# A change to a kernel

A Trainium2 kernel in Tile. Each change is traced through the code before it is run; then its result is given, and at the end why.

## The reference

~~~python
import numpy as np
def setup_inputs():
    m, k, n = 4096, 4096, 4096
    return {
        "a": np.random.randn(m, k).astype(np.float32),
        "b": np.random.randn(k, n).astype(np.float32),
        "alpha": np.float32(0.01),
    }
def reference(a: np.ndarray, b: np.ndarray, alpha: np.float32) -> np.ndarray:
    x = np.matmul(a, b)
    return np.where(x > 0, x, alpha * x)
import numpy as _np_drawn
_drawn = setup_inputs
def setup_inputs():
    _np_drawn.random.seed(242238721)
    return _drawn()
~~~

## The kernel

This version passes the check below. Parts that the changes do not touch are left out, as marked.

~~~python
from contextlib import ExitStack
import concourse.bass as bass
import concourse.tile as tile
from concourse import mybir
from concourse._compat import with_exitstack
from concourse.masks import make_identity
P = 128
DT = mybir.dt.float16
BF16 = mybir.dt.bfloat16
FP32 = mybir.dt.float32
U32 = mybir.dt.uint32
SQUARE = mybir.ActivationFunctionType.Square
I32 = mybir.dt.int32
ADD = mybir.AluOpType.add
SUB = mybir.AluOpType.subtract
MULT = mybir.AluOpType.mult
MAX = mybir.AluOpType.max
MIN = mybir.AluOpType.min
LE = mybir.AluOpType.is_le
GE = mybir.AluOpType.is_ge
X = mybir.AxisListType.X
XY = mybir.AxisListType.XY
KC = 8
KW = KC * P
KU = 4
RUNS = [2, 1]
NT = 512
MT = 4
RM = MT * P
TURNS = [[0], [0, 1], [1, 2, 3], [2, 3]]
CACHED = 2
LAST = 1
OTHERS = (0, 3)
KEPT_T = {CACHED: 1, 0: 2, 3: 2}
EVEN = 4.0
GREATEST = 1e7
LEAST = 1.0
@with_exitstack
def kernel_body(
    ctx: ExitStack,
    tc: tile.TileContext,
    a: bass.AP,
    b: bass.AP,
    alpha,
    out: bass.AP,
):
    nc = tc.nc
    M, K = a.shape
    K2, N = b.shape
    assert K == K2 == KU * KW
    alpha = float(alpha)
    G = M // (2 * RM)
    J = N // (2 * NT)
    small_pool = ctx.enter_context(tc.tile_pool(name="small", bufs=1))
    a_pool = ctx.enter_context(tc.tile_pool(name="ablk", bufs=2))
    x_pool = ctx.enter_context(tc.tile_pool(name="x", bufs=3))
    b_pool = ctx.enter_context(tc.tile_pool(name="bblk", bufs=2))
    a16_pool = ctx.enter_context(tc.tile_pool(name="a16", bufs=3))
    c_pool = ctx.enter_context(tc.tile_pool(name="c", bufs=2))
    dram_pool = ctx.enter_context(tc.tile_pool(name="kept", bufs=1, space=bass.MemoryType.DRAM))
    psum_pool = ctx.enter_context(tc.tile_pool(name="psum", bufs=1, space=bass.MemoryType.PSUM))
    ident = small_pool.tile([P, P], DT, name="ident")
    make_identity(nc, ident)
    ctx.enter_context(tc.manual_schedule())
    w = small_pool.tile([P, NT], DT, name="w")
    nc.vector.memset(w, 0.0)
    x = small_pool.tile([P, 8], FP32, name="x")
    nc.vector.memset(x, 0.0)
    b_two = [x_pool.tile([P, KC // 2, 2 * NT], FP32, name="b_in", tag="x") for _ in range(2)]
    b_in = [b_two[c // 4][:, c % 4, :] for c in range(KC)]
    a_in = x_pool.tile([P, MT, KW], FP32, name="a_in", tag="x")
    per = KC // RUNS[0]
    src = b[:per * P, :2 * NT].rearrange("(p c) n -> p c n", p=P)
    half = per * P // 2
    nc.sync.dma_start(a_in[:, 0, :half], a[:P, :half])
    nc.scalar.dma_start(a_in[:, 0, half:2 * half], a[:P, half:2 * half])
    nc.scalar.dma_start(b_in[0][:, :NT], src[:, 0, :NT])
    nc.sync.dma_start(b_in[0][:, NT:], src[:, 0, NT:])
    nc.scalar.activation(x, x, SQUARE)
    wp = psum_pool.tile([P, NT], FP32, name="wp", tag="ps3")
    for _ in range(11):
        nc.tensor.matmul(wp, w[:, :P], w, start=True, stop=True)
    at = {}
    bt = {}
    def new_a(g, h, u):
        if (g, h, u) not in at:
            tag = f"a{h + 1}{u // 2 + 1}"
            at[g, h, u] = a_pool.tile([P, KC // 2, RM, 2], DT, name=tag, tag=tag)
        return at[g, h, u]
    def new_b(j, u, nt):
        if (j, u, nt) not in bt:
            tag = f"b{u // 2 + 1}{nt + 1}"
            bt[j, u, nt] = b_pool.tile([P, KC, NT], DT, name=tag, tag=tag)
        return bt[j, u, nt]
    def load_a(row, k0, kw, tiles, to, dt=DT):
        kc = kw // P
        held = []
        def fetch():
            a16 = a16_pool.tile([P, 4 * tiles, kw // 4], dt, name="a16")
            for q in range(4):
                src = a[row:row + tiles * P, k0 + q * kw // 4:k0 + (q + 1) * kw // 4]
                nc.gpsimd.dma_start(a16[32 * q:32 * q + 32], src.rearrange("(g i) w -> i g w", i=32))
            held.append(a16)
        def turn(t0=0, t1=tiles):
            parts = to(t0, t1)
            n = kc // 2 // len(parts)
            src = (held[0][:, 4 * t0:4 * t1, :].rearrange("p g w -> p (g w)").bitcast(U32)
                   .rearrange("p (g j c) -> p g c j", j=32, c=kc // 2))
            for i, part in enumerate(parts):
                nc.vector.transpose(
                    part.rearrange("p c m e -> p c (m e)").bitcast(U32)
                    .rearrange("p c (g i) -> p g c i", i=32),
                    src[:, :, i * n:(i + 1) * n, :],
                )
        turn.held = held
        return fetch, turn
    def pieces_a(g, h, u, urgent=False):
        if u >= 2 or g:
            return [whole_half(g, h, mt, u // 2) for mt in range(MT) if u % 2 == 0]
        tiles = 2 * RUNS[u]
        kw = KW // RUNS[u]
        def piece(mt, tiles, r):
            def to(t0, t1):
                rows = slice((mt + t0) * P, (mt + t1) * P)
                return [new_a(g, h, u)[:, r * kw // P // 2:(r + 1) * kw // P // 2, rows, :]]
            row = ((g * 2 + h) * MT + mt) * P
            return load_a(row, u * KW + r * kw, kw, tiles, to)
# ... lines 128 to 131 left out
    def whole_half(g, h, mt, half):
        def to(t0, t1):
            rows = slice((mt + t0) * P, (mt + t1) * P)
            return [new_a(g, h, 2 * half + k)[:, :, rows, :] for k in range(2)]
        return load_a(((g * 2 + h) * MT + mt) * P, half * 2 * KW, 2 * KW, 1, to)
    def rows_of(mat, u, c, wide, whole):
        if u >= 2 or whole:
            per = 2 * KC
            k0 = u // 2 * 2 * KW
            c += u % 2 * KC
        else:
            per = KC // RUNS[u]
            k0 = u * KW + c // per * per * P
        return mat[k0:k0 + per * P, :].rearrange("(p c) n -> p c n", p=P)[:, c % per:c % per + wide, :]
    def b_rows(j, u, c, wide, nt=None, whole=False):
        n0 = j * 2 * NT + (nt or 0) * NT
        return rows_of(b[:, n0:n0 + (2 * NT if nt is None else NT)], u, c, wide, whole)
    def load_b(j, u, c, wide, nt):
        nc.gpsimd.dma_start(new_b(j, u, nt)[:, c:c + wide, :], b_rows(j, u, c, wide, nt))
    def place(g, h, mt, j, nt):
        row = ((g * 2 + h) * MT + mt) * P
        col = (j * 2 + nt) * NT
        return out[row:row + P, col:col + NT]
    def places(g, h, mt, j, nt):
        row = ((g * 2 + h) * MT + mt) * P
        col = (j * 2 + nt) * NT
        return out[row:row + 2 * P, col:col + NT].rearrange("(m p) n -> p m n", p=P)
    def plain(t):
        return t.rearrange("p c m e -> p (c m e)").rearrange("p (c m) -> p c m", c=KC)
    def a_cols(t, c, mt, is_plain=False):
        rows = slice(mt * P, (mt + 1) * P)
        return plain(t)[:, c, rows] if is_plain else t[:, c // 2, rows, c % 2]
    def new_bank(i):
        return psum_pool.tile([P, NT], FP32, name="ps", tag=f"ps{i}")
    stats = small_pool.tile([P, 3, 2, 16], FP32, name="stats")
# ... lines 167 to 169 left out
    class Measure:
        def __init__(self, which, parts, pairs, room=None):
            self.which, self.parts, self.pairs, self.room = which, parts, pairs, room
            self.held = []
        def place(self, n):
            if self.room is not None:
                return self.room[n] if isinstance(self.room, list) else self.room[:, n]
            return a16_pool.tile([P, 2048], BF16, name="sq", tag="a16")
        def square(self, n):
            to = self.place(n)
            nc.scalar.activation(to, self.parts[n], SQUARE)
            self.held.append(to)
        def begin(self):
            for n in range(3):
                self.square(n)
        def end(self):
            total, *more = self.held[:3]
            nc.vector.tensor_add(total, total, more[0])
            if len(self.held) == 3:
                self.square(3)
            nc.vector.tensor_add(total, total, more[1])
            nc.vector.tensor_add(total, total, self.held[3])
            fold(self.which, total, self.place(2), self.pairs)
    def fold(which, total, turned, pairs, weight=1.0):
        n = 1024
        nc.vector.tensor_add(total[:, :n], total[:, :n], total[:, n:2 * n])
        if not pairs:
            n = 512
            nc.vector.tensor_add(total[:, :n], total[:, :n], total[:, n:2 * n])
        nc.vector.transpose(turned[:, :n].bitcast(U32), total[:, :n].bitcast(U32))
        r = small_pool.tile([P, 16], FP32, name="r")
# ... lines 201 to 210 left out
    class MeasureFirst(Measure):
        def end(self):
            for pairs, n in ((False, 0), (True, 2)):
                if n:
                    self.square(3)
                total = self.held[n]
                nc.vector.tensor_add(total, total, self.held[n + 1])
                fold(self.which, total, self.held[n + 1], pairs, 2.0)
    def halves(t):
        t = t.rearrange("p x y -> p (x y)") if len(t.shape) == 3 else t.rearrange("p c m e -> p (c m e)")
        return [t[:, :2048], t[:, 2048:]]
    def mm(ps, h, u, mt, nt, c, first, last):
        nc.tensor.matmul(
            ps, a_cols(at[0, h, u], c, mt, (h, u) == (0, 0)), bt[0, u, nt][:, c, :],
            start=first, stop=last,
        )
# ... lines 227 to 235 left out
    for i, (_, h, u, _, _) in enumerate(steps):
        made = pieces_a(0, h, u, i == 1) if i else []
        more = []
        if u not in seen:
            more = [lambda u=u, c=c, nt=nt: load_b(0, u, c, 2, nt)
                    for c in range(0, KC, 2) for nt in range(2)]
# ... lines 242 to 249 left out
    def leaky(t):
        nc.vector.scalar_tensor_tensor(t, t, alpha, t, op0=MULT, op1=MAX if alpha <= 1 else MIN)
    def spill(t, h, mt, banks):
        for nt in range(2):
            kept = part[h][:, mt, nt * NT:(nt + 1) * NT]
            if t == 0:
                if nt:
                    nc.vector.tensor_copy(kept, banks[mt, nt])
                else:
                    nc.scalar.copy(kept, banks[mt, nt])
            else:
                nc.vector.tensor_add(kept, banks[mt, nt], kept)
    def leave_first(h, mt):
        kept = part[h][:, mt, :]
        leaky(kept)
        row = (h * MT + mt) * P
        if h == 0:
            nc.sync.dma_start(out[row:row + P, :2 * NT], kept)
        else:
            stores.append((out[row:row + P, :2 * NT], kept))
    runs = RUNS[0]
    rw = per * P
    a_rounded = a_pool.tile([P, MT, KW], DT, name="a_rounded", tag="a22")
# ... lines 273 to 275 left out
    for what, i, *more in order:
        if what == "a":
# ... lines 278 to 280 left out
            if (i, r) != (0, 0):
                nc.sync.dma_start(a_in[:, i:i + tiles, k], src)
        elif i:
            nc.sync.dma_start(b_in[i], b_rows(0, 0, i, 1)[:, 0, :])
    a0 = new_a(0, 0, 0)
    both = []
    def round_a(i, r, tiles):
        k = slice(r * rw, (r + 1) * rw)
        nc.vector.tensor_copy(a_rounded[:, i:i + tiles, k], a_in[:, i:i + tiles, k])
    def turn_a(i, r, tiles):
# ... lines 291 to 294 left out
        else:
            tag = "ps7" if r else f"ps{4 + i}"
            turned = psum_pool.tile([P, per, 2 if r else 1, P], DT, name="turned", tag=tag)
# ... lines 298 to 311 left out
    def round_b(i):
        for nt, copy in ((0, nc.scalar.copy), (1, nc.vector.tensor_copy)):
            copy(new_b(0, 0, nt)[:, i, :], b_in[i][:, nt * NT:(nt + 1) * NT])
    there = {"a": [], "b": []}
    waiting = []
    late = []
    banks = {}
    open_bank = {"late": False}
    def mm0(mt, c, nt, stop=False):
        if (mt, nt) == (MT - 1, 1) and not open_bank["late"]:
            late.append(c)
            return
        started = (mt, nt) in banks
        if not started:
            banks[mt, nt] = new_bank(2 * mt + nt)
        mm(banks[mt, nt], 0, 0, mt, nt, c, not started, stop)
    def work(keep=0):
        now = waiting[:len(waiting) - keep]
        del waiting[:len(now)]
        for nt in range(2):
            for mt, c in now:
                mm0(mt, c, nt)
    def ahead(n):
        return next(m for m in range(len(order) - n) if order[n + 1 + m][0] == "b")
# ... lines 336 to 358 left out
    room = x_pool.tile([P, 4, KC // 2 * RM], BF16, name="room", tag="x")
    part[0] = x_pool.tile([P, MT, 2 * NT], FP32, name="part", tag="x")
    for fetch in fetches[1]:
        fetch()
    for nt in range(2):
# ... lines 364 to 374 left out
    c_rooms = [c_pool.tile([P, 2048], BF16, name="sq", tag=f"c{n % 2}") for n in range(4)]
    first_columns = [
        Measure(1, halves(bt[0, 0, nt]) + halves(bt[0, 1, nt]), False, places)
        for nt, places in enumerate((room, c_rooms))]
    for i in range(1, len(steps)):
        t, h, u, first, last = steps[i]
        head = 0 if not new[i] else KC // 2 if last else KC
        groups = [([(mt, c) for c in range(head) for mt in range(MT)], None)]
        if i == 4:
# ... lines 384 to 398 left out
        if first:
            banks = {(mt, nt): new_bank(2 * mt + nt) for mt in range(MT) for nt in range(2)}
            if h not in part:
                part[h] = x_pool.tile([P, MT, 2 * NT], FP32, name="part", tag="x")
        for g, (todo, leaves) in enumerate(groups):
            for mt, c in todo:
                for nt in range(2):
                    mm(banks[mt, nt], h, u, mt, nt, c, first and c == 0, last and c == KC - 1)
            if i == 5 and g > 1:
                spill(t, h, leaves, banks)
            for piece, turn in enumerate(following):
                if where[piece] == g:
                    turn()
            if leaves is not None and (i != 5 or g == 1):
                spill(t, h, leaves, banks)
            if leaves is not None and t and i != 5:
                leave_first(h, leaves)
        if i == 3:
            for m in first_columns:
                m.begin()
        if i == 4:
            for m in first_columns:
                m.end()
        if i == 5:
            for mt in range(MT):
                leave_first(h, mt)
        if i == 5:
            first_measure = Measure(0, halves(at[0, 1, 0]) + halves(at[0, 1, 1]), True, room)
            first_measure.begin()
            last_columns = [
                Measure(1, halves(bt[0, 2, nt]) + halves(bt[0, 3, nt]), False, places)
                for nt, places in enumerate((room, c_rooms))]
            for n in range(4):
                last_columns[1].square(n)
        if i == 6:
            first_measure.end()
            for n in range(4):
                last_columns[0].square(n)
    last_columns[0].end()
    kept = dram_pool.tile([2, KU * KW, NT], DT, name="kept")
    kept_t = {(name, j): dram_pool.tile([2, P, KC * NT], DT, name=f"kept_{name}_{j}")
              for name in ("t3", "t2") for j in KEPT_T}
    kept_half = {j: dram_pool.tile([2, 2, P, KC * NT], DT, name=f"kept_half{j}") for j in (LAST, *OTHERS)}
    regions = [(0, j) for j in range(1, J)]
    regions += [(g, j) for g in range(1, G) for j in ([2, 0, 3, 1] if g < G - 1 else [2, 0, 1, 3])]
    def fetch_b(i, quads, ks):
        if i >= len(regions):
            return
        for half, nt in quads:
            for k in ks:
                fetch_unit(i, 2 * half + k, nt)
    def move_t(name, j, t, k, out, queue=nc.sync):
        ends = kept_t[name, j][k], t.rearrange("p c n -> p (c n)")
        queue.dma_start(*(ends if out else ends[::-1]))
    def fetch_unit(i, u, nt, later=False):
        g, j = regions[i]
        half = u // 2
        t = b_pool.tile([P, KC, NT], DT, name="b", tag=f"b{half + 1}{nt + 1}")
        have_b[i, u, nt] = t
        if later:
            nc.vector.memset(t[:, :1, :1], 0.0)
        if g > KEPT_T.get(j, G) and (half, nt) == (0, 1):
            move_t("t3", j, t, u, False)
        elif g and j == CACHED:
            nc.sync.dma_start(t, rows_of(kept[nt], u, 0, KC, True))
        elif half and (g and j == LAST or g > 1 and j in OTHERS):
            nc.sync.dma_start(t.rearrange("p c n -> p (c n)"), kept_half[j][u - 2, nt])
        else:
            for c in range(0, KC, 4):
                nc.gpsimd.dma_start(t[:, c:c + 4, :], b_rows(j, u, c, 4, nt, g > 0))
            if j == CACHED:
                wide = KC // (RUNS + [1, 1])[u]
                for c in range(0, KC, wide):
                    nc.sync.dma_start(rows_of(kept[nt], u, c, wide, False), t[:, c:c + wide, :])
    have_b = {(0, u, nt): bt[1, u, nt] for u in range(2) for nt in range(2)}
    s = {}
    whole_s = {}
    first_a = at[0, 0, 0]
    def flat(t):
        if t is first_a:
            return plain(t).rearrange("p (c e) m -> p c m e", e=2)
        return t.rearrange("p c m e -> p (c m e)")
    def like(t, other):
        return t if other is first_a else t.rearrange("p c m e -> p (c m e)")
    def a_sum(to, x0, x1, op):
        if x0 is first_a or x1 is first_a:
            f = lambda t: flat(t) if t is first_a else t
        else:
            f = flat
        nc.vector.tensor_tensor(f(to), f(x0), f(x1), op)
    def new_s(g, name):
        t = whole_s[g, name] = x_pool.tile([P, 2, KC // 2, RM, 2], DT, name=name, tag="x")
        for k in range(2):
            s[g, name, k] = t[:, k]
        return t
    def sum_a(g, name):
        blk = lambda h, half, k: at[g, h, 2 * half + k]
        if name != "s3" and (g, name, 0) not in s:
            new_s(g, name)
        for k in range(2):
            if name == "s1":
                a_sum(s[g, "s1", k], blk(1, 0, k), blk(1, 1, k), ADD)
            elif name == "s2":
                a_sum(s[g, "s2", k], s[g, "s1", k], blk(0, 0, k), SUB)
            elif name == "s3":
                s[g, "s3", k] = blk(1, 0, k)
                a_sum(s[g, "s3", k], blk(0, 0, k), blk(1, 0, k), SUB)
            else:
                a_sum(s[g, "s4", k], blk(0, 1, k), s[g, "s2", k], SUB)
    def operand(g, name, k):
        if name[0] == "s":
            return s[g, name, k]
        return at[g, int(name[1]) - 1, 2 * (int(name[2]) - 1) + k]
    def b_sum(to, x0, x1, op):
        f = lambda t: t.rearrange("p c n -> p (c n)")
        nc.vector.tensor_tensor(f(to), f(x0), f(x1), op)
    def measure(i, which, x, y):
        if which:
            tiles = [have_b[i, 2 * x + k, y] for k in ((1, 0) if regions[i][0] else (0, 1))]
        else:
            tiles = [at[regions[i][0], x, 2 * y + k] for k in range(2)]
        parts = halves(tiles[0]) + halves(tiles[1])
        if tiles[0] is first_a:
            return MeasureFirst(which, parts, None)
        return Measure(which, parts, not which)
    junk = small_pool.tile([P, NT], BF16, name="junk")
    rows_made = []
    def square_rows(piece, n, to):
        for q in range(4):
            nc.scalar.activation(junk, piece[:, q, :], SQUARE, accum_out=to[:, 4 * n + q:4 * n + q + 1])
    def note_rows(but=0):
        while len(rows_made) > but:
            r = rows_made.pop(0)
            for n, op in enumerate((MAX, MIN, ADD)):
                nc.vector.tensor_tensor(stats[:, n, 0], stats[:, n, 0], r, op)
    def judge(line):
        ends = small_pool.tile([P, 3, 2], FP32, name="ends")
        for n, op in enumerate((MAX, MIN, ADD)):
            nc.vector.tensor_reduce(ends[:, n], stats[:, n], axis=X, op=op)
        lines = dram_pool.tile([P, 6], FP32, name="lines")
        nc.sync.dma_start(lines, ends.rearrange("p n w -> p (n w)"))
        nc.sync.dma_start(line, lines.rearrange("p k -> (p k)").rearrange("(o k) -> o k", o=1))
        yield
        by = line.rearrange("o (p n w) -> o n w p", n=3, w=2)
        most, least, total, ok, more = (
            small_pool.tile([1, 2], FP32, name=name) for name in ("most", "least", "total", "ok", "more"))
        for t, n, op in ((most, 0, MAX), (least, 1, MIN), (total, 2, ADD)):
            nc.vector.tensor_reduce(t, by[:, n], axis=X, op=op)
        nc.vector.tensor_scalar(more, least, EVEN, None, op0=MULT)
        nc.vector.tensor_tensor(ok, most, more, LE)
        for t, limit, op in ((most, GREATEST, LE), (least, LEAST, GE), (total, 1e30, LE)):
            nc.vector.tensor_scalar(more, t, limit, None, op0=op)
            nc.vector.tensor_tensor(ok, ok, more, MULT)
        good = small_pool.tile([1, 1], I32, name="good")
        nc.vector.tensor_tensor(good, ok[:, :1], ok[:, 1:], MULT)
        yield good
    A11, A12, A22 = (0, 0, 0), (0, 0, 1), (0, 1, 1)
    B11, B12, B21, B22 = ((1, half, nt) for half in range(2) for nt in range(2))
    EARLY = {
        (1, 3): [B11], (1, 1): [B11], (2, 3): [B21], (2, 1): [B12], (3, 1): [B21],
    }
    MEASURED = {
# ... lines 561 to 563 left out
    PRODUCTS = [("a11", 0, 0), ("a12", 1, 0), ("s2", 0, 0), ("s3", 0, 1), ("s1", 0, 0), ("a22", 1, 0), ("s4", 1, 1)]
    HALF = NT // 2
    QUARTER = KC * HALF
    kept_s2 = dram_pool.tile([2, P, KC * RM], DT, name="kept_s2")
    kept_q = {name: dram_pool.tile([4, P, QUARTER], DT, name=f"kept_q{name}") for name in ("a22", "s4", "s1")}
    FIRST = {(2, 0), (2, 3), (3, 0), (3, 1), (3, 3)}
    kept_s3 = dram_pool.tile([P, QUARTER], DT, name="kept_s3")
    kept_x21 = {name: dram_pool.tile([P, QUARTER], DT, name=f"kept_x{name}") for name in ("a22", "s4")}
    side = 0
    def a_quarter(t):
        return t.rearrange("p (c m e) -> p c m e", m=HALF, e=2)
    def b_quarter(t):
        return t.rearrange("p (c n) -> p c n", n=HALF)
    def quarters_of_b(i, half, nt):
        return {(k, n): have_b[i, 2 * half + k, nt][:, :, n * HALF:(n + 1) * HALF]
                for k in range(2) for n in range(2)}
    def quarters_of_a(g, name):
        return {(h, k): operand(g, name, k)[:, :, h * HALF:(h + 1) * HALF, :] for h in range(2) for k in range(2)}
    def t3_of_b(y):
        nc.vector.tensor_tensor(y[0, 1], y[1, 1], y[0, 1], SUB)
    def sums_of_b(y, to, some=(2, 4, 1)):
        tt = nc.vector.tensor_tensor
        f = lambda n: b_quarter(to[n])
        if 2 in some:
            tt(f(2), y[0, 1], y[0, 0], ADD)
        if 4 in some:
            tt(f(4), y[1, 0], f(2), SUB)
        if 1 in some:
            tt(f(1), y[1, 1], f(2), SUB)
    def sums_of_a(g, name, room, some=(1, 2, 3, 4), made=None):
        x = {key: q.rearrange("p c m e -> p c (m e)") for key, q in quarters_of_a(g, name).items()}
        made = {} if made is None else made
        def make(n, x0, x1, op):
            if n not in some:
                return
            made[n] = room(n)
            f = lambda t: made[t].rearrange("p (c m) -> p c m", m=2 * HALF) if isinstance(t, int) else x[t]
            nc.vector.tensor_tensor(f(n), f(x0), f(x1), op)
            nc.sync.dma_start(kept_q[name][n - 1], made[n])
        make(1, (1, 0), (1, 1), ADD)
        make(2, 1, (0, 0), SUB)
        make(3, (0, 0), (1, 0), SUB)
        make(4, (0, 1), 2, SUB)
    def x21(g, name):
        return operand(g, name, 0)[:, :, HALF:, :]
    def by_chunk(t):
        return t.rearrange("p c m e -> p c (m e)") if len(t.shape) == 4 else t.rearrange("p (c m) -> p c m", m=2 * HALF)
    def keep_x21(g, name):
        if g < G - 1:
            nc.sync.dma_start(by_chunk(kept_x21[name]), by_chunk(x21(g, name)))
    def load_x21(g, name):
        if g:
            for c in range(KC // 2):
                nc.sync.dma_start(by_chunk(x21(g, name))[:, c], by_chunk(kept_x21[name])[:, c])
    def sums_of_s3(g, some, room=None):
        x = {key: by_chunk(q) for key, q in quarters_of_a(g, "s3").items()}
        rooms = s3_rooms(g)
        sx = {n: by_chunk(room) for n, room in rooms.items()}
        for n in some:
            if n == 4:
                sx[4] = by_chunk(room)
            x0, x1, op = {1: (x[1, 0], x[1, 1], ADD), 2: (sx[1], x[0, 0], SUB),
                          3: (x[0, 0], x[1, 0], SUB), 4: (x[0, 1], sx[2], SUB)}[n]
            nc.vector.tensor_tensor(sx[n], x0, x1, op)
            if n == 4:
                nc.sync.dma_start(kept_s3, room)
    def s3_rooms(g):
        return {1: x21(g, "a22"), 2: x21(g, "s4"), 3: x21(g, "s3")}
    def load_sums(name, to, which, queue=nc.sync):
        for n in which:
            queue.dma_start(to[n], kept_q[name][n - 1])
    def quarter_product(xq, yq, to, first=False, by_row=False, banks=1):
        order = [(c, m) for c in range(KC) for m in range(2)]
        if by_row:
            order = [(c, m) for m in range(2) for c in range(KC)]
        for c, m in order:
            rows = slice(m * P, (m + 1) * P)
            nc.tensor.matmul(
                to[m], xq[:, c // 2, rows, c % 2], yq[:, c, :],
                start=first and c == 0 and m < banks, stop=c == KC - 1, skip_group_check=True,
            )
    def into(bank):
        return [bank[:, m * HALF:(m + 1) * HALF] for m in range(2)]
    def pair(bank):
        return bank.rearrange("p (m n) -> p m n", m=2)
    def new_a16(_=None):
        return a16_pool.tile([P, QUARTER], DT, name="q16", tag="a16")
    def load_s2(g, k, later=False):
        t = s[g, "s2", k]
        if later:
            nc.vector.memset(t[:, 0, :1, :1], 0.0)
        nc.sync.dma_start(t.rearrange("p c m e -> p (c m e)"), kept_s2[k])
    def keep_s2(g):
        for k in range(2):
            nc.sync.dma_start(kept_s2[k], s[g, "s2", k].rearrange("p c m e -> p (c m e)"))
    def next_a(g, h, half):
        made = [p for k in range(2) for p in pieces_a(g, h, 2 * half + k)]
        return made
    in_quarters = False
    Y, Z = [4, 5, 6, 7], [0, 1, 2, 3]
    for i, (g, j) in enumerate(regions):
        ks = (1, 0) if in_quarters else (0, 1)
        late_s2 = in_quarters
        final = i == len(regions) - 1
        turning = i + 1 < len(regions) and regions[i + 1][0] != g
        B = lambda half, nt, k: have_b[i, 2 * half + k, nt]
        in_first = (g, j) in FIRST
        if in_first:
            shared_bank = Z[1]
            Y, Z = [Z[2], Z[3], Y[0], Z[0]], [Y[1], Y[2], Z[1], Y[3]]
        else:
            Y, Z = Z, Y
        def keep_half(some=(0, 1)):
            for nt in some:
                for k in ks:
                    nc.sync.dma_start(kept_half[j][k, nt], B(1, nt, k).rearrange("p c n -> p (c n)"))
        def product(n, banks, first):
            name, half, nt = PRODUCTS[n]
            if in_first:
                for k in ks:
                    for q in (0, 1, 3, 2):
                        for c in range(KC):
                            for m, to in enumerate(into(banks[q])):
                                nc.tensor.matmul(
                                    to, a_cols(operand(g, name, k), c, q // 2 * 2 + m),
                                    B(half, nt, k)[:, c, q % 2 * HALF:(q % 2 + 1) * HALF],
                                    start=False, stop=(k, c) == (ks[-1], KC - 1), skip_group_check=True,
                                )
                return
            ks_here = (0, 1) if n == 0 and second_of_group else ks
            todo = [(k, c) for k in ks_here for c in range(KC)]
            order = [(mt, k, c) for k, c in todo for mt in range(MT)]
            if n == 0 or n == 2 and in_fourth:
                order[-16:] = [(mt, k, c) for mt in range(MT) for k, c in todo[-4:]]
            elif n == 1:
                order[:16] = [(mt, k, c) for mt in range(MT) for k, c in todo[:4]]
            if n == 0 and late_s2:
                order = [(mt, k, c) for k in ks_here for mts in ((0, 1), (2, 3)) for c in range(KC) for mt in mts]
            for mt, k, c in order:
                t = operand(g, name, k)
                nc.tensor.matmul(
                    banks[mt], a_cols(t, c, mt, t is first_a), B(half, nt, k)[:, c, :],
                    start=first and (k, c) == todo[0], stop=(k, c) == todo[-1], skip_group_check=not first,
                )
        def new_c(side):
            pairs = [c_pool.tile([P, 2, NT], FP32, name="c", tag=f"c{side}") for _ in range(2)]
            return pairs, [pairs[mt // 2][:, mt % 2, :] for mt in range(MT)]
        def onto(y, r, n):
            if in_first:
                return into(y[2 * r + n])
            return [y[2 * r + m][:, n * HALF:(n + 1) * HALF] for m in range(2)]
        def pieces(pairs, banks):
            if in_first:
                return [(pairs[q // 2][:, :, q % 2 * HALF:(q % 2 + 1) * HALF], pair(banks[q])) for q in range(4)]
            return [(pairs[mt // 2][:, mt % 2, :], banks[mt]) for mt in range(MT)]
        def keep(banks, side):
            pairs, kept = new_c(side)
            for to, bank in pieces(pairs, banks):
                nc.scalar.copy(to, bank)
            return pairs, kept
        def add_pieces(pairs, banks):
            for to, bank in pieces(pairs, banks):
                nc.vector.tensor_add(to, bank, to)
        def fourth_in_quarters(banks, tq, sx):
            pairs, kept = new_c(side)
            b = quarters_of_b(i, 0, 1)
            x = quarters_of_a(g, "s3")
            one, other, third, fourth = banks
            t = lambda n: b_quarter(tq[n])
            block = lambda r, n: pairs[r][:, :, n * HALF:(n + 1) * HALF]
            quarter_product(x[0, 1], b[1, 0], into(fourth), True)
            quarter_product(x[0, 0], b[0, 0], into(one), True)
            nc.scalar.copy(block(0, 0), pair(one))
            quarter_product(x[1, 1], t(4), into(third), True)
            nc.scalar.copy(block(1, 0), pair(third))
            quarter_product(sx[2], t(2), into(one))
            nc.scalar.copy(block(0, 1), pair(one))
# ... lines 741 to 778 left out
            def copied(r, n, bank):
                room = pairs[r][:, :, n * HALF:(n + 1) * HALF]
                nc.scalar.copy(room, pair(bank))
                return room
            def more(r, n, room):
                if in_first:
                    nc.vector.tensor_add(pair(y[2 * r + n]), pair(y[2 * r + n]), room)
                    return
                for m, to in enumerate(onto_y(r, n)):
                    nc.vector.tensor_add(to, to, room[:, m])
# ... lines 789 to 813 left out
        def sixth_in_quarters(pairs, banks, v_pairs, v, y, tq, sq):
# ... lines 815 to 821 left out
            def more(r, n, t):
                block = pairs[r][:, :, n * HALF:(n + 1) * HALF]
                nc.vector.tensor_add(block, pair(t), block)
            def following(n, room=None):
                next_s[n] = new_a16() if room is None else room
                load_sums("s4", next_s, (n,), nc.scalar)
# ... lines 828 to 842 left out
            next_t[4] = tq[2]
            if not final:
                sums_of_b(y7, next_t, (4,))
            quarter_product(sx(3), b[0, 1], into(chain))
            nc.scalar.copy(one, chain)
            more(1, 1, chain)
            following(1, sq.get("last"))
            quarter_product(sx(4), b[1, 1], into(other))
            more(0, 1, other)
            following(3, sq.get("room"))
            quarter_product(x[1, 1], t(4), into(one))
            more(1, 0, one)
# ... lines 855 to 884 left out
        def nothing():
            while True:
                yield
# ... lines 888 to 948 left out
            def more(mt, n, bank):
                nc.vector.tensor_add(part(kept[mt], n), bank, part(kept[mt], n))
# ... lines 951 to 980 left out
        def add(acc, banks):
            for to, bank in zip(acc, banks):
                nc.vector.tensor_add(to, bank, to)
        def add_v():
            for to, more in zip(u2_pairs, v_pairs):
                f = lambda t: t.rearrange("p m n -> p (m n)")
                nc.vector.tensor_add(f(to), f(to), f(more))
        def leave(pairs, h, nt, some=(0, 1)):
            for r, t in enumerate(pairs):
                if r not in some:
                    continue
                leaky(t.rearrange("p m n -> p (m n)"))
                nc.sync.dma_start(places(g, h, 2 * r, j, nt), t)
        if i == 0:
            for u, nt in ((2, 0), (2, 1), (3, 0), (3, 1)):
# ... lines 996 to 1005 left out
        def fetch_a(h, half, n):
            if n == 0:
                coming["rows", h, half] = small_pool.tile([P, 16], FP32, name="rows", tag=f"rows{half}")
            coming[h, half][n][0]()
        def square_a(h, half, n):
            square_rows(coming[h, half][n][1].held[0], n, coming["rows", h, half])
            if n == MT - 1:
                rows_made.append(coming["rows", h, half])
        def turn_a_in(h, half, n):
            coming[h, half][n][1]()
            square_a(h, half, n)
        def bring_a(h, half, some=range(MT)):
            if turning:
                for n in some:
                    fetch_a(h, half, n)
                    turn_a_in(h, half, n)
        y = [new_bank(Y[mt]) for mt in range(MT)]
        z = [None if in_first and mt == 2 else new_bank(Z[mt]) for mt in range(MT)]
        middle, late_ones, fifth, sixth = MEASURED.get((g, j), (None, [], None, None))
        middle = middle and measure(i, *middle)
        late_ones = [measure(i, *x) for x in late_ones]
        first_of_group = i == 0 or regions[i - 1][0] != g
        in_quarters = g > 0 and not turning
        in_fourth = in_quarters and not first_of_group
        next_first = not final and regions[i + 1] in FIRST
        second_of_group = in_fourth and regions[i - 2][0] != g
        early = [measure(i, *block) for block in EARLY.get((g, j), [])]
        have_t2 = g > KEPT_T.get(j, G)
        at_once, afterwards = ([], early) if in_first or have_t2 else (early[:1], early[1:])
        for m in at_once:
            m.begin()
        if first_of_group and g:
            keep_s2(g)
        if in_first:
            shared = new_bank(shared_bank)
            first_in_quarters(y, shared, z, first_t, first_s)
            new_s(g, "s2")
            load_s2(g, ks[0])
        else:
            product(0, y, True)
        if second_of_group:
            sums_of_s3(g, (2,))
        for m in at_once:
            m.end()
        if not in_first:
            for mt in range(MT):
                nc.scalar.copy(z[mt], y[mt])
        if second_of_group:
            sums_of_a(g, "s1", new_a16)
        if have_t2:
            for k in ks:
                t = have_b[i, k, 0] = b_pool.tile([P, KC, NT], DT, name="b", tag="b11")
                move_t("t2", j, t, k, False, nc.scalar)
        for m in afterwards:
            m.begin()
            if have_t2:
                m.end()
        if middle:
            middle.begin()
        for k in ks:
            if have_t2:
                if late_s2:
                    load_s2(g, ks[1], True)
                break
            b_sum(B(0, 1, k), B(1, 1, k), B(0, 1, k), SUB)
            if late_s2 and k == ks[0]:
                load_s2(g, ks[1], True)
            b_sum(B(0, 0, k), B(0, 1, k), B(0, 0, k), ADD)
            if g == KEPT_T.get(j):
                move_t("t3", j, B(0, 1, k), k, True)
                move_t("t2", j, B(0, 0, k), k, True)
        if middle:
            middle.end()
        if i == 0:
            last_columns[1].end()
        for m in [] if have_t2 else afterwards:
            m.end()
        if final:
            judged = judge(a16_pool.tile([1, P * 6], FP32, name="line", tag="a16"))
            next(judged)
        if g == 1 and j in OTHERS or (g, j) == (0, LAST):
            keep_half((0,))
        note_rows()
        if first_of_group:
            sum_a(g, "s3")
            if g:
                sum_a(g, "s4")
        bring_a(0, 0, range(1 if g else 4))
        product(1, z, False)
        if turning and g:
            b_sum(B(1, 0, ks[0]), B(1, 0, ks[0]), B(0, 0, ks[0]), SUB)
            t3_of_b(quarters_of_b(i, 0, 1))
            bring_a(0, 0, [1, 2])
        u1_pairs, _ = keep(z, side)
        if in_fourth:
            s5 = {n: new_a16() for n in (4, 2, 1)}
            load_sums("s1", s5, (4, 2, 1))
        leave(u1_pairs, 0, 0)
        if g:
            bring_a(0, 0, [3])
        if in_fourth:
            b_sum(B(1, 0, ks[0]), B(1, 0, ks[0]), B(0, 0, ks[0]), SUB)
        if final:
            good = next(judged)
        if (g, j) == (0, LAST):
            keep_half((1,))
        for k in [] if in_fourth else ks[1:] if turning and g else ks:
            b_sum(B(1, 0, k), B(1, 0, k), B(0, 0, k), SUB)
        if turning and g:
            for n in range(3):
                fetch_a(0, 1, n)
        if first_of_group and g:
            keep_x21(g, "s4")
            sums_of_a(g, "s4", new_a16)
        if not g:
            bring_a(0, 1)
        product(2, y, False)
        if late_ones:
            late_ones[0].begin()
        u2_pairs, u2 = keep(y, 1 - side)
        if g:
            t = x_pool.tile([P, 4, QUARTER], DT, name="q", tag="x")
        if in_fourth:
            s5[3] = t[:, 3]
            load_sums("s1", s5, (3,))
            if g == 1 and j in OTHERS:
                keep_half((1,))
        if turning and g:
            tq, sx4 = {2: t[:, 0], 4: t[:, 1], 1: t[:, 2]}, t[:, 3]
            sums_of_b(quarters_of_b(i, 0, 1), tq, (2, 4, 1))
            nc.sync.dma_start(sx4, kept_s3)
        if in_fourth:
            b_sum(B(0, 0, ks[0]), B(1, 1, ks[0]), B(0, 0, ks[0]), SUB)
            y7 = quarters_of_b(i, 0, 1)
            column_halves = [slice(n * HALF, (n + 1) * HALF) for n in range(2)]
            less_t2 = [(B(1, 0, ks[1])[:, :, n], B(1, 0, ks[1])[:, :, n], B(0, 0, ks[1])[:, :, n]) for n in column_halves]
            into_t1 = [(B(0, 0, ks[1])[:, :, n], B(1, 1, ks[1])[:, :, n], B(0, 0, ks[1])[:, :, n]) for n in column_halves]
            for some in less_t2, into_t1:
                for x in some:
                    nc.vector.tensor_tensor(*x, SUB)
                if g > 1 and some is less_t2:
                    t3_of_b(y7)
        else:
            for k in ks:
                b_sum(B(0, 0, k), B(1, 1, k), B(0, 0, k), SUB)
        if i == 0:
            sum_a(g, "s4")
        if late_ones:
            late_ones[0].end()
        if in_quarters and first_of_group:
            sq = {4: t[:, 3]}
            sums_of_a(g, "a22", lambda n: sq.setdefault(n, sq[4] if n == 4 else new_a16()))
            sq["room"] = t[:, 3]
            keep_x21(g, "a22")
        z = [new_bank(Z[mt]) for mt in range(MT)]
        def s3_fourth(room):
            if second_of_group:
                sums_of_s3(g, (4,), room)
            else:
                nc.sync.dma_start(room, kept_s3)
        if in_fourth:
            y6 = quarters_of_b(i, 1, 0)
            t5 = {2: t[:, 0], 1: t[:, 1], 4: t[:, 2]}
            y5 = quarters_of_b(i, 0, 0)
            t3_of_b(y5)
            sums_of_b(y5, t5)
            if g == 1:
                t3_of_b(y7)
            tq, sq = {}, {}
            def for_the_fourth():
                tq[2] = new_a16()
                sums_of_b(y7, tq, (2,))
                yield
                tq[1] = new_a16()
                sums_of_b(y7, tq, (1,))
                s3_fourth(t[:, 0])
                yield
                sq[1] = new_a16()
                load_sums("a22", sq, (1,))
                tq[4] = t[:, 2]
                sums_of_b(y7, tq, (4,))
                yield
            v_pairs, v = new_c(side)
            fifth_in_quarters(y, z, t5, s5, v_pairs, for_the_fourth())
            z = [new_bank(Z[n]) for n in (2, 3, 1, 0)]
            t6 = {2: t[:, 1], 1: t[:, 3], 4: t[:, 2]}
            late = t[:, 0]
            fetch_b(i + 1, [(0, 0)], (1, 0))
# ... lines 1194 to 1201 left out
            sums_of_b(y6, tq, (4,))
        elif turning and g:
            v_pairs, v, parts = fourth_in_quarters(z, tq, {**s3_rooms(g), 4: a_quarter(sx4)})
            if turning:
                for n in range(3):
                    turn_a_in(0, 1, n)
            for n, (to, bank) in enumerate(parts):
                nc.vector.tensor_add(to, bank, to)
            if turning:
                add_v()
            if turning:
                z = [new_bank(Z[mt]) for mt in range(MT)]
                for mt in range(MT):
                    nc.scalar.copy(z[mt], u2[mt])
        else:
            product(3, z, True)
            v_pairs, v = keep(z, side)
        if in_quarters and first_of_group:
            tq = {2: t[:, 0], 1: t[:, 1], 4: t[:, 2]}
        fetch_b(i + 1, [(0, 1)], (1, 0) if in_fourth else (0, 1) if turning and g else ks)
        if turning:
            new_s(g + 1, "s2")
            if g:
                bring_a(0, 1, [3])
            note_rows(1)
            for n in range(3):
                fetch_a(1, 0, n)
            turn_a_in(1, 0, 0)
            fetch_a(1, 0, 3)
            load_x21(g, "a22")
            load_x21(g, "s4")
        for m in late_ones[1:]:
            m.begin()
            m.end()
        if in_quarters and first_of_group:
            t3_of_b(quarters_of_b(i, 1, 0))
            sums_of_b(quarters_of_b(i, 1, 0), tq)
            t3_of_b(quarters_of_b(i, 1, 1))
            add_v()
        if not in_fourth:
            product(4, y, False)
        if turning:
            new_s(g + 1, "s1")
        if in_quarters:
            banks = [new_bank(Z[n]) for n in range(MT)]
            tq, sq = sixth_in_quarters(u2_pairs, banks, v_pairs, v, y, tq, sq)
        else:
            add(v, y)
            leave(v_pairs, 1, 1)
        if turning:
            for n in range(1, MT):
                turn_a_in(1, 0, n)
            note_rows(1)
        if fifth:
            fifth = measure(i + 1, *fifth)
            fifth.begin()
            fifth.end()
        if not in_fourth:
            fetch_b(i + 1, [(0, 0)], ks)
        if not in_quarters:
            product(5, z, False)
            if g:
                for mt in range(MT):
                    nc.scalar.copy(u2[mt], z[mt])
            else:
                add(u2[::-1], z[::-1])
        if turning:
            bring_a(1, 1, range(3))
            for k in range(2):
                fetch_unit(i + 1, 2 + k, 0, True)
        else:
            fetch_b(i + 1, [(1, 0)], (1, 0) if in_quarters else ks)
        leave(u2_pairs, 1, 0)
        if sixth:
            sixth = measure(i + sixth[0], *sixth)
            sixth.begin()
            sixth.end()
        if turning:
            note_rows()
            fetch_a(1, 1, 3)
            coming[1, 1][3][1]()
            for name in ("s1", "s2"):
                sum_a(g + 1, name)
        if in_quarters:
            if first_of_group:
                sums_of_s3(g, (1, 3))
            rest = y, new_bank(Z[3]), new_bank(Z[2]), tq, sq
            if final:
                even, last = seventh_at_the_end(*rest, new_bank(Z[1]), new_bank(Z[0]))
            else:
                first_t, first_s = {}, {}
                between = for_the_first(tq, sq, first_t, first_s) if next_first else nothing()
                kept_c = seventh_in_quarters(*rest, between)
                fetch_b(i + 1, [(1, 1)], (1, 0))
                if not next_first:
                    new_s(g, "s2")
                    load_s2(g, 1)
                leave(kept_c, 0, 1)
        else:
            product(6, y, False)
            fetch_b(i + 1, [(1, 1)], ks)
            kept_c, _ = keep(y, side)
            if turning:
                square_a(1, 1, 3)
            leave(kept_c, 0, 1)
        side = 1 - side
    back = dram_pool.tile([MT, P, NT], FP32, name="back")
    about_to_leave = 2 * regions[-1][0], 2 * regions[-1][1] + 1
    with tc.If(even == 0):
        for m in range(M // RM):
            a_blocks = []
            for u in range(KU):
                t = a_pool.tile([P, KC // 2, RM, 2], BF16, name="a", tag=f"a{u // 2 + 1}{m % 2 + 1}")
                for mt in range(0, MT, 2):
                    to = lambda t0, t1: [t[:, :, (mt + t0) * P:(mt + t1) * P, :]]
                    fetch, turn = load_a((m * MT + mt) * P, u * KW, KW, 2, to, BF16)
                    fetch()
                    turn()
                a_blocks.append(t)
            for n in range(N // NT):
                banks = [new_bank(n % 2 * 4 + mt) for mt in range(MT)]
                cols = slice(n * NT, (n + 1) * NT)
                for u in range(KU):
                    t = b_pool.tile([P, KC, NT], BF16, name="b", tag=f"b{u // 2 + 1}{n % 2 + 1}")
                    src = b[u * KW:(u + 1) * KW, cols].rearrange("(p c) n -> p c n", p=P)
                    nc.gpsimd.dma_start(t, src)
                    for c in range(KC):
                        for mt in range(MT):
# ... lines 1330 to 1333 left out
                for mt in range(MT):
                    t = c_pool.tile([P, 2, NT], FP32, name="c", tag=f"c{side}")[:, 0]
                    nc.scalar.copy(t, banks[mt])
                    leaky(t)
                    if (m, n) == about_to_leave:
                        nc.sync.dma_start(back[mt], t)
                        nc.gpsimd.dma_start(last[mt][1], back[mt])
                    else:
                        nc.sync.dma_start(out[(m * MT + mt) * P:(m * MT + mt + 1) * P, cols], t)
    for to, t in last:
        nc.sync.dma_start(to, t)
_INS = ['a', 'b', 'alpha']
_OUTS = [((4096, 4096), 'float32')]
_NUMBERS = {'alpha': 0.009999999776482582}
def kernel(**inputs):
# ... lines 1349 to 1352 left out
    from concourse.bass_utils import run_bass_kernel_spmd as _run
    nc = _bacc.Bacc("TRN2", target_bir_lowering=False, num_devices=1)
    arrays, args = {}, []
    for name in _INS:
# ... lines 1357 to 1363 left out
        args.append(nc.dram_tensor(f"in_{name}_dram", a.shape, _mybir.dt.from_np(a.dtype), kind="ExternalInput").ap())
    for i, (shape, dtype) in enumerate(_OUTS):
        dt = _mybir.dt.from_np(_np.dtype(dtype))
        args.append(nc.dram_tensor(f"out_{i}_dram", shape, dt, kind="ExternalOutput").ap())
# ... lines 1368 to 1373 left out
~~~

## The check

Each version is built for the chip and then run in the instruction-level simulator with its race detector on. The run must end, and the outputs must be finite and agree with the reference within bounds. A version can fail by a data race, a semaphore race, a deadlock, NaN or inf, wrong values, a read of memory that it has not written, or a refusal by the build. The simulator fills memory that was never written with NaN and refuses most reads of bytes that still belong to an earlier tile. Tile gives a tile its slot at its first write; tiles of one tag take their slots in the order in which the code first writes them, while other ready work may be reordered; a deadlock over slots is found when the kernel is built. The race detector takes semaphore waits and drains, with what follows from them, as order. Queue order serves between TensorE's matmuls and transposes, except in the row-tile case below; on another engine it does not order a compute instruction's write after an earlier compute instruction's read, whatever the distance. It also counts as data races, when nothing orders them, two engines on one PSUM bank and 32-partition quadrant, reads included; two matmuls from different row tiles of one tiling mode into one bank and quadrant; and two Pool instructions in which different Q7 cores both read or both write the same 16 partitions, the cores being counted from each operand's start partition. A wait on an engine's compute instruction covers its earlier compute instructions. Most reads of SBUF or PSUM bytes last written under another tensor's name are refused, padding included.

## Change 1, to the kernel above

~~~diff
--- before.py
+++ after.py
@@ -32,6 +32,7 @@
 LAST = 1
 OTHERS = (0, 3)
 KEPT_T = {CACHED: 1, 0: 2, 3: 2}
+KEPT_IN = {(LAST, 0): 0, (LAST, 1): 0, (0, 0): 1, (0, 1): 1, (3, 0): 1, (3, 1): 0}
 EVEN = 4.0
 GREATEST = 1e7
 LEAST = 1.0
@@ -461,7 +462,7 @@
             move_t("t3", j, t, u, False)
         elif g and j == CACHED:
             nc.sync.dma_start(t, rows_of(kept[nt], u, 0, KC, True))
-        elif half and (g and j == LAST or g > 1 and j in OTHERS):
+        elif half and g > KEPT_IN.get((j, nt), G):
             nc.sync.dma_start(t.rearrange("p c n -> p (c n)"), kept_half[j][u - 2, nt])
         else:
             for c in range(0, KC, 4):
@@ -673,10 +674,12 @@
             Y, Z = [Z[2], Z[3], Y[0], Z[0]], [Y[1], Y[2], Z[1], Y[3]]
         else:
             Y, Z = Z, Y
-        def keep_half(some=(0, 1)):
-            for nt in some:
-                for k in ks:
-                    nc.sync.dma_start(kept_half[j][k, nt], B(1, nt, k).rearrange("p c n -> p (c n)"))
+        def keep_half(nt, behind=False):
+            for k in ks if KEPT_IN.get((j, nt)) == g else ():
+                t = B(1, nt, k).rearrange("p c n -> p (c n)")
+                if behind:
+                    nc.vector.tensor_copy(t[:, :1], t[:, :1])
+                nc.sync.dma_start(kept_half[j][k, nt], t)
         def product(n, banks, first):
             name, half, nt = PRODUCTS[n]
             if in_first:
@@ -1083,8 +1086,10 @@
         if final:
             judged = judge(a16_pool.tile([1, P * 6], FP32, name="line", tag="a16"))
             next(judged)
-        if g == 1 and j in OTHERS or (g, j) == (0, LAST):
-            keep_half((0,))
+        keep_half(0, not g)
+        if i == 0:
+            for k in ks:
+                nc.sync.dma_start(kept_half[0][k, 0], bt[0, 2 + k, 0].rearrange("p c n -> p (c n)"))
         note_rows()
         if first_of_group:
             sum_a(g, "s3")
@@ -1107,8 +1112,8 @@
             b_sum(B(1, 0, ks[0]), B(1, 0, ks[0]), B(0, 0, ks[0]), SUB)
         if final:
             good = next(judged)
-        if (g, j) == (0, LAST):
-            keep_half((1,))
+        if i == 0:
+            keep_half(1)
         for k in [] if in_fourth else ks[1:] if turning and g else ks:
             b_sum(B(1, 0, k), B(1, 0, k), B(0, 0, k), SUB)
         if turning and g:
@@ -1128,8 +1133,7 @@
         if in_fourth:
             s5[3] = t[:, 3]
             load_sums("s1", s5, (3,))
-            if g == 1 and j in OTHERS:
-                keep_half((1,))
+            keep_half(1)
         if turning and g:
             tq, sx4 = {2: t[:, 0], 4: t[:, 1], 1: t[:, 2]}, t[:, 3]
             sums_of_b(quarters_of_b(i, 0, 1), tq, (2, 4, 1))
@@ -1265,6 +1269,8 @@
                     nc.scalar.copy(u2[mt], z[mt])
             else:
                 add(u2[::-1], z[::-1])
+        if not g and i:
+            keep_half(1)
         if turning:
             bring_a(1, 1, range(3))
             for k in range(2):
~~~

### Trace

1. The diff, hunk by hunk.
 - `KEPT_IN` is new: pair (j, nt) to the group g in which half 1 of b is stored.
 - `fetch_unit` takes its branch from `kept_half` by `g > KEPT_IN.get((j, nt), G)`.
 - `keep_half(nt, behind)` now stores one nt, only if `KEPT_IN` equals g, optionally after a one-column in-place `tensor_copy`.
 - After `judged`: `keep_half(0, not g)` on every trip, and at i == 0 two new sync DMAs from `bt[0, 2 + k, 0]` (tag b21) into `kept_half[0][k, 0]`.
 - After product 1: `keep_half(1)` only at i == 0.
 - In the `in_fourth` block: `keep_half(1)` unconditionally.
 - After product 5: `keep_half(1)` for g = 0, i > 0.

2. Regions. M = N = 4096, RM = NT = 512, so G = J = 4. `regions` is (0,1), (0,2), (0,3), (1,2), (1,0), (1,3), (1,1), (2,2), (2,0), (2,3), (2,1), (3,2), (3,0), (3,1), (3,3). Column block (0,0) is computed by the `steps` part before this loop.

3. Is every fetch from `kept_half` preceded by its store? For j = 1, `KEPT_IN` is 0 for both nt: stores at i = 0, first fetch for region 6 (g = 1), 1 > 0. For (3,1) the value is 0: store at i = 2 by the new call after product 5; first fetch for region 5, (1,3). For (3,0) it is 1: store at i = 5, first fetch for region 9. For (0,0) and (0,1) it is 1: stores at i = 4, first fetch for region 8. For j = 2 the default is G = 4, so g > 4 never holds, and `CACHED` is caught earlier for g > 0. Every fetch follows a store of the same [k, nt] in the code.

4. Are the stored values still raw? For nt = 0 the store stands before `b_sum(B(1, 0, k), B(1, 0, k), B(0, 0, k), SUB)`. For nt = 1 in g = 0, the printed code of trip i = 2 uses B(1, 1, k) only as a source (`b_sum(B(0, 1, k), B(1, 1, k), ...)`, `b_sum(B(0, 0, k), B(1, 1, k), ...)`), and `fetch_b(i + 1, [(1, 1)], ks)` comes after product 6. For g = 1, j = 0 the call precedes `t3_of_b(y7)`, which touches half 0. The raw contents are stored each time.

5. The row order in K: a tile of b loaded in g = 0 is kept and used in g ≥ 1, where a load from `b` itself has whole=True. In `rows_of`, u >= 2 takes the same path as whole, so u = 2, 3 have one layout in both. `kept_half` has shape [2, 2, P, KC * NT] and is indexed [u - 2, nt] on load and [k, nt] on store, which agree.

6. The in-place `tensor_copy(t[:, :1], t[:, :1])` is fp16 in SBUF on VectorE, one element per partition. It rewrites its own value. Its consumers see the same tile, whose accesses are tracked. The operand is legal. Only i = 0 reaches it: for g = 0 and nt = 0, only (1, 0) in `KEPT_IN` has value 0.

7. The new DMAs at i = 0. Source: `bt[0, 2 + k, 0]`, made by `new_b(0, 2 + k, 0)`: tag `f"b{u // 2 + 1}{nt + 1}"` = b21 for u = 2 and u = 3. `b_pool` has bufs=2, so these two tiles fill both b21 slots. Their printed last readers were the last `steps` products and the squares of `last_columns[0]`, at i == 6 of that earlier loop. Does anything take the slots before the new read at region trip 0?

8. At trip 0 the tiles `have_b[0, 2, 0]` and `have_b[0, 3, 0]` belong to j = 1. `have_b` begins with only u in range(2), so u = 2 and 3 come later. The place is `if i == 0: for u, nt in ((2, 0), (2, 1), (3, 0), (3, 1)):`, whose body is partly left out. Some facts are fixed by printed lines, though: `keep_half(0, not g)` itself evaluates `B(1, 0, k)`, that is `have_b[0, 2 + k, 0]`, and reads both tiles, just before the new DMAs. Those tiles must exist and have been written by then. `new_b` and `fetch_unit` both give half 1, nt 0 the tag b21. The next tiles of b21 are therefore first written earlier in the code than the new read of `bt[0, 2 + k, 0]`.

9. Occupancy of b21, in order of first write: slot 0 and slot 1 hold `bt[0,2,0]` and `bt[0,3,0]`; then `have_b[0,2,0]` and `have_b[0,3,0]` need the same two slots. Before the change the old tiles were free by the end of the `steps` part. Now each old tile has one more accessor, the sync DMA into `kept_half[0][k, 0]`, and a slot is released only after all accessors of its tile.

10. Could the new read simply be moved ahead? It waits only on its own source, so the question is what stands in front of it. On the sync queue `keep_half(0, True)` issues `dma_start(kept_half[1][k, 0], t)` with t from `have_b[0, 2 + k, 0]`, for k = 0 and 1, and only then the new DMAs follow. Those stores need the load of `have_b[0, 2 + k, 0]`. That load needs a b21 slot. The slot needs the release of `bt[0, 2 + k, 0]`. The release needs the new DMA, which is behind those stores in the same issuing engine's stream, kept as written by `tc.manual_schedule()`. The cycle is closed: store of the new tile, load of the new tile, release of the old one, new read, store of the new tile.

11. The vector stream holds a second ring. The `tensor_copy` on `have_b[0, 2, 0]`, and `product(1, z, False)` on TensorE after it, also wait for that load. The slots are two and the needed live tiles of tag b21 are four at that point, so no order of the DMAs makes room while the code order of first writes stands.

12. Would it be a stale read instead? The read names the old tile, and tile lifetimes include it, so the slot is withheld from the new tile and the bytes are not overwritten. The failure shows as slots that never come free, found while building.

13. The remaining piece: `kept_half[0][k, 0]` is written again at i = 4 by `keep_half(0, not g)`, since `KEPT_IN[(0, 0)]` is 1, and is first fetched for region 8. The early write has no reader before it is replaced by the same raw values. It brings no wrong value; only its source matters.

14. Weighing. The rest of the store and fetch schedule is consistent (steps 3 to 6). The reads of `bt[0, 2 + k, 0]` at trip 0 come after both b21 slots have been claimed by the j = 1 tiles and lie behind an access to those tiles on the sync queue. The hidden lines of the `if i == 0` block could alter this only by placing these blocks under another tag, which no printed line suggests. The forecast is a deadlock over slots of tag b21, reported at the build.

Verdict before the run: it deadlocks (chance of passing: 5 in 100).

### Result

The version deadlocked.

~~~text
DeadlockException: Deadlock detected!
Tile b_1022 (needed by I-1023, InstDMACopy from kernel.py::469) is waiting for a slot of tag 'b21' of pool 'bblk' (bufs=2); all of that tag's slots are held by b21_500, b21_603.
If the tiles on a line above must be live at the same time, raise bufs= for their tag or give some of them another tag.
  line 1374, in kernel: with _tile.TileContext(nc) as tc:
~~~

## Trying a fix

Steps 8 to 10 found this: b_1022 waits for tag b21, whose two slots b21_500 and b21_603 hold through the trip 0 reads of `bt[0, 2 + k, 0]`. Those reads must come before the first b21 tile of j = 1, hence directly after `kept_half` is made.

~~~diff
--- before.py
+++ after.py
@@ -441,4 +441,6 @@
               for name in ("t3", "t2") for j in KEPT_T}
     kept_half = {j: dram_pool.tile([2, 2, P, KC * NT], DT, name=f"kept_half{j}") for j in (LAST, *OTHERS)}
+    for k in range(2):
+        nc.sync.dma_start(kept_half[0][k, 0], bt[0, 2 + k, 0].rearrange("p c n -> p (c n)"))
     regions = [(0, j) for j in range(1, J)]
     regions += [(g, j) for g in range(1, G) for j in ([2, 0, 3, 1] if g < G - 1 else [2, 0, 1, 3])]
@@ -1088,7 +1090,4 @@
             next(judged)
         keep_half(0, not g)
-        if i == 0:
-            for k in ks:
-                nc.sync.dma_start(kept_half[0][k, 0], bt[0, 2 + k, 0].rearrange("p c n -> p (c n)"))
         note_rows()
         if first_of_group:
~~~

The two stores now precede every b21 tile of the region loop and depend only on blocks loaded in the `steps` part, so both slots can be released. The blocks are still raw, and trip 4 writes the same values again before the first fetch. The remaining risk is a second fault, hidden by the build error, in the rearranged stores of half 1 or in left-out lines; the printed order shows none. Chance of passing: 85 in 100.

The patched version passed the check.

The run confirms that the patch cures the fault: both stores stay, ahead of the first writes that reuse their sources' slots. The patched version was not run on a chip. No wait is added by hand and no printed part of the change is lost. The run does not show the early stores to be of use, since trip 4 writes the same bytes again before any fetch. The sentence "Those reads must come before the first b21 tile of j = 1" is stricter than the fault asks: the reads must only not wait behind something that needs the new tiles. The run tried one such place, and does not show it to be the only one.

## Why change 1 failed

The rule comes from the check's terms, the message and step 9: a tag has bufs slots, and an old tile keeps its slot until its last access is past. Such a reader must not wait, through its own queue or through other engines, for an access to the tile that is waiting for that slot. Here the access stands ahead of the reader on the sync queue. The message does not print this ring; it follows from the code order under `manual_schedule()`. Before the change, no printed line of the region loop read `bt[0, 2, 0]` or `bt[0, 3, 0]`, so their slots depended on nothing in that loop.

On a chip. The build stops while the instructions are being ordered, so no program exists and nothing reaches a chip.

The trace in hindsight. The forecast was right. Steps 9 and 10 decided it, and the passing run of the patched version bears them out.

Step 11 is false where it says "The vector stream holds a second ring". The `tensor_copy` and `product(1, z, False)` wait for the load, but neither is an access that releases `bt[0, 2 + k, 0]`. The `tensor_copy` is only one more link of the ring in step 10, between load and store. Step 11 is also false where it says "no order of the DMAs makes room while the code order of first writes stands". The patched version only issues the same two DMAs earlier on sync, leaves the order of first writes to b21 as it was, and passes.

Step 8 rested in part on the left-out body of `if i == 0: for u, nt in ...`. The message settles the doubt about the tag. The harmless rewrite in step 13 recounts correctly.

To carry over. When a change adds a read of an older block, find its tag and bufs, and check that nothing ahead of the read on its queue is an access to the tiles that wait for those slots, or waits for such an access, directly or through another engine.
